# A change to a kernel

A Trainium2 kernel in raw Bass. Each change is traced through the code before it is run; then its result is given, and at the end why.

## The inputs

From the reference program:

~~~python
D_MODEL = 1024
BATCH = 1
SEQ = 256
DEPTH = 2
CTX_LEN = 256
GRID_W = 64
N_BRANCH = 3
BRANCH_W = D_MODEL // 2
RET_HEADS = 4
RET_DK = BRANCH_W // RET_HEADS
DIFF_HEADS = 4
DIFF_DV = BRANCH_W // DIFF_HEADS
DIFF_DQK = DIFF_DV // 2
MLP_GROUPS = 4
MLP_GW = BRANCH_W // MLP_GROUPS
CHUNK = 128
RET_CHUNK = 128
Q_BLOCK = 128
ROPE_BASE = 10000.0
EPS = 1e-6
KV_SIZES = (BRANCH_W, BRANCH_W, BRANCH_W, BRANCH_W)
REST_SIZES = (BRANCH_W,) * 7 + (N_BRANCH * D_MODEL,)
IN_SIZES = KV_SIZES + REST_SIZES
KV_COLS = 4 * BRANCH_W
IN_COLS = KV_COLS + 7 * BRANCH_W + N_BRANCH * D_MODEL
HEAD_DIM = 64
SB_HEADS = 8
FOX_HEADS = 8
DSA_HEADS = 8
DSA_KV_HEADS = 2
DSA_GROUP = DSA_HEADS // DSA_KV_HEADS
IDX_HEADS = 4
IDX_DIM = 64
BRANCH_WIDTH = SB_HEADS * HEAD_DIM
D_FF = 4 * D_MODEL
ROPE_THETA = 500000.0
ROT_DIM = HEAD_DIM // 4
TOPK_MAX = 256
NORM_EPS = 1e-6
COL_TOTAL = sum(COL_SIZES)
COL_SPLITS = tuple(sum(COL_SIZES[:i + 1]) for i in range(len(COL_SIZES) - 1))
def setup_inputs(seed=0):
    out = dict(first_inputs(seed))
    for name, value in second_inputs(seed + 1).items():
        if name != "x":
            out[name + "_2"] = value
    return out
def setup_inputs(seed=0):
    import zlib
    import numpy as np
    out = dict(_drawn_inputs(seed))
    spreads = {}
    factors = {'diff_lambda_k': 4.013, 'g_mix_2': 2.68, 'g_final_2': 2.712}
    for name, (base, spread) in spreads.items():
        noise = np.random.default_rng([zlib.crc32(name.encode()), seed]).standard_normal(out[name].shape)
        drawn = base * np.exp(spread * noise) if base else spread * noise
        out[name] = jnp.asarray(drawn.astype(out[name].dtype))
    for name, factor in factors.items():
        out[name] = (out[name] * factor).astype(out[name].dtype)
    return out
~~~

## The kernel

This version passes the check below. Parts that the changes do not touch are left out, as marked.

~~~python
import math
from contextlib import ExitStack, contextmanager
import numpy as np
import concourse.bass as bass
from concourse import mybir
F32, F32R, BF16, I32 = mybir.dt.float32, mybir.dt.float32r, mybir.dt.bfloat16, mybir.dt.int32
ACT, ALU, AX = mybir.ActivationFunctionType, mybir.AluOpType, mybir.AxisListType
P = 128
D = 1024
S = 256
TT = S // P
KT = D // P
CH = 512
SLAB_K = 2
MODZ, MODW, MODN = 8, 3, 256
SLOTS = 4
DEPTH = 2
W = 512
# ... lines 19 to 27 left out
PART = 32
PAIRS = H2 // 2
IN1 = 11 * W + 3 * D
QA, KA, VA, QB, KB, VB, FL, QC, KC, VC, QI, KI, WI, GL = np.cumsum(
    [0, W, W, W, W, W, W, NF, W, 128, 128, 256, 64, NI]).tolist()
IN2 = GL + 3 * D
RK, RV, DKc, DV, RQ, RG, DQ, DG, MU, MV, MG = (i * W for i in range(11))
# ... lines 35 to 37 left out
    def __call__(self, sem, n=1):
# ... lines 39 to 53 left out
def constants():
    p = np.arange(P)
    tok = np.arange(S, dtype=np.float32)
    rows, cols = (np.arange(S) // 64).astype(np.float32), (np.arange(S) % 64).astype(np.float32)
# ... lines 58 to 61 left out
        both = np.stack([np.cos(ang), np.sin(ang)], axis=1).astype(np.float32)
# ... lines 63 to 73 left out
    parts = dict(
        ident=np.eye(P, dtype=np.float32), pick=pick.reshape(P, -1), rope_r=angles(DK1), rope_d=angles(DH), reach=reach,
# ... lines 76 to 100 left out
def build(nc, g, out):
# ... lines 102 to 111 left out
    with ExitStack() as ctx:
        def sem(name):
            return ctx.enter_context(nc.semaphore(name))
# ... lines 115 to 132 left out
        tT = sb("tT", [P, 4, H1, S])
# ... lines 134 to 139 left out
        h_pairs = [[buf[:, 2 * q:2 * q + 2] for q in range(KT // 2)] for buf in (hhi, hlo)]
# ... lines 141 to 151 left out
        normed = sb_at("normed", [P, TT, D], F32, place["o"] + D * 4)
        cb = place["at"]
        state = sb("state", [P, H1, 2, DK1])
        cdkT = sb("cdkT", [P, H1, S])
# ... lines 156 to 173 left out
        modT = sb("modT", [P, 2, KT, 2])
# ... lines 175 to 179 left out
        ident, later, every, upto = cst["ident"], cst["later"], cst["every"], cst["upto"]
# ... lines 181 to 232 left out
        g_banks = ctx.enter_context(nc.psum_tensor("G", [P, 4, CH], F32))
        a_banks = ctx.enter_context(nc.psum_tensor("A", [P, 4, CH], F32))
        G = [g_banks[:, i] for i in range(4)]
        A = [a_banks[:, i] for i in range(4)]
# ... lines 237 to 240 left out
        HB_FIRST = [A[0], A[3], A[3], A[3]]
# ... lines 242 to 268 left out
        projected, evacuated, out_projected, out_evacuated = (sem(n) for n in (
            "projected", "evacuated", "out_projected", "out_evacuated"))
# ... lines 271 to 273 left out
        rms_ready, norm_ready, h_turned, h_high, h_split = (sem(n) for n in (
            "rms_ready", "norm_ready", "h_turned", "h_high", "h_split"))
# ... lines 276 to 280 left out
        roped, turned, turned_copied = sem("roped"), sem("turned"), sem("turned_copied")
        state_v, state_sum, state_copied = sem("state_v"), sem("state_sum"), sem("state_copied")
        ret_scores, ret_weights, ret_cross, cross_read, ret_out, ret_read = (sem(n) for n in (
            "ret_scores", "ret_weights", "ret_cross", "cross_read", "ret_out", "ret_read"))
        diff_scores, diff_max, diff_exp, diff_mixed, diff_aT, diff_out, diff_read = (sem(n) for n in (
            "diff_scores", "diff_max", "diff_exp", "diff_mixed", "diff_aT", "diff_out", "diff_read"))
# ... lines 287 to 293 stand in the diff
        branch_out, merged = sem("branch_out"), sem("merged")
        idx_dots, idx_relu, idx_summed = (sem(n) for n in ("idx_dots", "idx_relu", "idx_summed"))
        forget_in, forget_exp, forget_log, forget_ready, cum_out, cum_copied = (sem(n) for n in (
# ... lines 297 to 309 left out
        N_FIRST = sizes["ident"] + sizes["pick"]
# ... lines 311 to 323 left out
        GATE_HOMES = [RK, RQ, DKc, DQ, RV, DV]
# ... lines 325 to 332 left out
        def _(sp):
            w = Tally(sp)
            def slab(mat, row, col, slot, n=CH):
                sp.wait_ge(lo_ready, w(lo_ready))
                src = mat[bass.ds(row, SLAB_K * P), bass.ds(col, n)].rearrange("(k p) n -> p k n", p=P)
                sp.dma_start(raw[:, slot, :, 0:n], src).then_inc(raw_full[slot], 16)
# ... lines 339 to 345 left out
            def mod_slab():
# ... lines 347 to 350 left out
                if i < 4 * SLOTS:
                    h, part = divmod(q, 2)
                    src = flat["w_mod"][part * D // 2:(part + 1) * D // 2, h * D + c * MODN:h * D + (c + 1) * MODN]
                    if i >= MODZ:
                        sp.wait_ge(mod_used, w(mod_used))
                    sp.dma_start(modz[:, i % MODZ], src.rearrange("(k p) n -> p k n", p=P)).then_inc(modz_full[i % MODZ], 16)
                else:
                    src = flat["w_mod"][l * D + q * SLAB_K * P:l * D + (q + 1) * SLAB_K * P, c * CH:(c + 1) * CH]
                    src = src.rearrange("(k p) n -> p k n", p=P)
                    if i >= 4 * SLOTS + MODW:
                        sp.wait_ge(modw_used, w(modw_used))
                    sp.dma_start(modw[:, i % MODW], src).then_inc(modw_full[i % MODW], 16)
# ... lines 363 to 446 left out
        def _(act):
            w = Tally(act)
            def link(ins):
                ins.then_inc(act_step, 1)
                act.wait_ge(act_step, w(act_step))
            def split(slot, n=CH):
                act.wait_ge(raw_full[slot], w(raw_full[slot], 16))
                act.activation(whi[:, slot, :, 0:n], raw[:, slot, :, 0:n], ACT.Copy).then_inc(hi_ready, 1)
# ... lines 455 to 460 left out
            def evacuate(p, dst, func, scale=None, n=CH, beside=None):
                split_chunk_but_last(n, beside)
                for t in range(TT):
                    act.wait_ge(projected, w(projected))
                    act.activation(dst[t], G[2 * p + t][:, 0:dst[t].shape[-1]], func, scale=1.0 if scale is None else scale[t])\
                       .then_inc(evacuated, 1)
                split(SLOTS - 1, n)
                if beside is not None:
                    beside(SLOTS - 1)
# ... lines 470 to 486 left out
            def columns(dst, c):
                return [dst[:, t, bass.ds(c, CH)] for t in range(TT)]
# ... lines 489 to 493 left out
            def turned_high(scale, shift, banks=HB, quarters=range(4), high=h_pairs[0]):
                for q in quarters:
                    act.wait_ge(h_turned, w(h_turned))
# ... lines 497 to 502 left out
                    ins.then_inc(h_high, 1)
# ... lines 504 to 507 left out
            def copy_turned(dsts, scales):
                for n, (dst, scale) in enumerate(zip(dsts, scales)):
                    act.wait_ge(turned, w(turned))
                    act.activation(dst, A[n % 4][:, 0:dst.shape[-1]], ACT.Copy, scale=scale).then_inc(turned_copied, 1)
            def split_high(dsts, bank=0):
                for n, dst in enumerate(dsts, bank):
                    act.wait_ge(split_turned, w(split_turned))
                    act.activation(dst, A[n % 4][:], ACT.Copy).then_inc(split_hi, 1)
# ... lines 516 to 531 left out
            def square_sum(src, t, n):
                part = ss[:, 2 * n + t:2 * n + t + 1]
                act.activation(junk[:, n * CH:(n + 1) * CH], src, ACT.Square, accum_out=part).then_inc(squared, 1)
# ... lines 535 to 553 left out
            def merge(more, in_first, final=False, beside=None, first=0, edge=None):
# ... lines 555 to 582 left out
                for n in range(D // CH):
                    act.wait_ge(weights_used, w(weights_used))
                    split(2 * n)
                    for t in range(TT):
                        act.wait_ge(projected, w(projected))
                        act.activation(oproj[:, t, n * CH:(n + 1) * CH], G[2 * n + t][:], ACT.Copy).then_inc(out_evacuated, 1)
# ... lines 589 to 602 left out
            def mod_copy():
                act.wait_ge(mod_used, w(mod_used, SLOTS))
                act.activation(modrow[:], A[2][:, 0:MODN], ACT.Copy).then_inc(mod_copied, 1)
            def first_chunks():
                def next_split(n):
                    act.wait_ge(weights_used, w(weights_used))
                    split(n % SLOTS)
# ... lines 610 to 622 left out
                for n in (4, 5, 6):
                    next_split(n)
                mod_copy()
# ... lines 626 to 634 stand in the diff
                for c, col in enumerate((RK, RQ, DKc)):
                    for t in range(TT):
                        act.wait_ge(projected, w(projected))
                        act.activation(z[:, t, col:col + W], (G[0:2], G[2:4], A[0:2])[c][t][:], ACT.Copy).then_inc(evacuated, 1)
                    split((13 + c) % SLOTS)
            for n, (is_x, l, full) in enumerate(PASSES):
# ... lines 641 to 658 left out
                elif n == 2:
                    evacuate(0, columns(z, RK), ACT.Copy)
# ... lines 661 to 666 left out
                heads_dst = [((cdkT[:] if a == 2 and not is_x else tT[:, a])[:, 2 * b:2 * b + 2], DH ** -0.5 if a == 3 else 1.0)
                             for a in range(4) for b in range(2)]
                def copy_heads(g):
                    act.wait_ge(turned, w(turned))
                    dst, scale = heads_dst[g]
                    act.activation(dst.rearrange("p h s -> p (h s)"), A[g % 2][:], ACT.Copy, scale=scale).then_inc(turned_copied, 1)
                def beside_rv(s):
                    copy_heads(s)
                def beside_dv(s):
# ... lines 676 to 685 stand in the diff
                        decays((s + 2,), l)
                    elif s == SLOTS - 2:
# ... lines 688 to 693 left out
                elif n == 2:
                    evacuate(1, columns(z, RV), ACT.Copy)
                if n == 0:
                    act.wait_ge(evacuated, 2 * TT + 3 * TT)
# ... lines 698 to 704 left out
                def copy_states():
                    for b, bank in enumerate(STATE_BANKS[n]):
                        act.wait_ge(state_sum, w(state_sum))
                        act.activation(state[:, 2 * b:2 * b + 2].rearrange("p h d n -> p (h d n)"), bank[:], ACT.Copy,
# ... lines 709 to 711 left out
                elif n == 2:
                    evacuate(0, columns(z, DKc), ACT.Copy)
# ... lines 714 to 721 left out
                else:
                    evacuate(1, columns(z, DQ) if full else ctx_values, ACT.Copy, beside=beside_dq if full else beside_ctx_dv)
                if n == 0:
# ... lines 725 to 731 stand in the diff
                late_dst = [columns(z, c) for c in LATE + GATE_HOMES]
                if n == 0:
# ... lines 734 to 743 left out
                for h in range(H1):
# ... lines 745 to 756 left out
                    for t in range(TT):
                        act.wait_ge(diff_out, w(diff_out))
                        act.activation(o[:, 2, t, h * P:(h + 1) * P], G[t][:, 0:P], ACT.Copy).then_inc(diff_read, 1)
# ... lines 760 to 763 left out
                def silu(c):
                    act.activation(z[:, :, c:c + W], z[:, :, c:c + W], ACT.Silu).then_inc(gates_ready, 1)
                def sigmoid(c):
                    home = z[:, :, GATE_HOMES[c]:GATE_HOMES[c] + W]
                    act.activation(home, home, ACT.Sigmoid).then_inc(gates_ready, 1)
# ... lines 769 to 790 left out
                def beside_merge(u):
# ... lines 792 to 797 left out
                    if u == 2 and n < 2:
                        act.wait_ge(stream_scale, w(stream_scale))
                        for t in range(TT):
                            act.activation(normed[:, t], (cx if is_x else x)[:, t], ACT.Copy, scale=rstd[:, t:t + 1]).then_inc(norm_ready, 1)
# ... lines 802 to 824 left out
            def layer(l):
# ... lines 826 to 828 left out
                if l == 0:
                    for q in range(4):
                        act.wait_ge(h_turned, w(h_turned))
# ... lines 832 to 834 left out
                        ins.then_inc(h_high, 1)
# ... lines 836 to 856 left out
                def copy_weights(j):
                    act.wait_ge(sm_turned, w(sm_turned))
                    act.activation(tmp[:, j % 2, 1], PAIR[j % 2][:, :, 0:3 * P], ACT.Copy).then_inc(sm_copied, 1)
# ... lines 860 to 867 left out
                def outputs_high(j):
                    grp, q = divmod(j // 2, 2)
                    act.wait_ge(heads_out, w(heads_out))
                    act.activation(two_kt(ohi[:, grp], 4)[q], OUT[q][:], ACT.Copy).then_inc(split_hi, 1)
# ... lines 872 to 926 left out
                def squared_high(j):
                    for n in range(2):
                        act.wait_ge(ff_sq, w(ff_sq))
                        act.activation(squares_hi[j % 2][:, 2 * n:2 * n + 2], squares_of(j, n), ACT.Copy).then_inc(split_hi, 1)
                def step(j):
# ... lines 932 to 939 left out
                    else:
                        for n, pair in enumerate(UP_PAIRS):
                            act.wait_ge(up_done, w(up_done))
                            act.activation(frelu[:, n].rearrange("p (b s) -> p b s", b=2), pair[:, :, S:2 * S], ACT.Copy)                               .then_inc(up_copied, 1)
# ... lines 944 to 963 left out
                for t in range(TT):
# ... lines 965 to 972 left out
                    act.activation(x[:, t, 0:CH], frelu[:, t], ACT.Copy, scale=rstd[:, t:t + 1]).then_inc(out_scaled, 1)
# ... lines 974 to 978 left out
        def _(dve):
            w = Tally(dve)
            def link(ins):
                ins.then_inc(dve_step, 1)
                dve.wait_ge(dve_step, w(dve_step))
            def norm(src):
                dve.wait_ge(rms_ready, w(rms_ready))
                link(dve.reciprocal(rstd[:, 0:TT], rms[:, 0:TT]))
                for t in range(TT):
                    dve.tensor_scalar(normed[:, t], src[:, t], rstd[:, t:t + 1], None, ALU.mult).then_inc(norm_ready, 1)
            def stream_low(n, quarters):
                a = 0 if PASSES[n][0] else 1
                turned_low(lambda k: modT[:, 1, k, a:a + 1], lambda k: modT[:, 0, k, a:a + 1], HB_FIRST if n == 0 else HB_EDGE,
                           quarters, h_ctx_pairs if n == 2 else h_pairs)
            def turned_low(scale, shift, banks=HB, quarters=range(4), pairs=h_pairs):
                for q in quarters:
                    high, low = pairs[0][q], pairs[1][q]
                    dve.wait_ge(h_high, w(h_high))
                    parts = [(k, banks[q][:, (k % 2) * S:(k % 2 + 1) * S]) for k in range(2 * q, 2 * q + 2)]
                    if shift is not None:
# ... lines 999 to 1002 left out
                        ins = dve.tensor_tensor(low, both, high.bitcast(F32), ALU.subtract)
                    else:
                        for k, part in parts:
# ... lines 1006 to 1011 stand in the diff
            mods = {"n": 0}
            def mod_accs(c):
                return [(a, A[2 + a], modacc[:, a]) for a in range(2)] if c < 6 else [(0, A[c - 4], modacc[:, c - 6])]
            def mod_slab():
                i = mods["n"]
                mods["n"] += 1
                c, q = divmod(i, SLOTS)
# ... lines 1019 to 1033 left out
            def mod_slabs(count):
                for _ in range(count):
                    mod_slab()
# ... lines 1037 to 1051 left out
            def first_shift_scale(q):
                ks = slice(2 * q, 2 * q + 2)
                rows = A[2][:, MODN:MODN + 4 * KT].rearrange("p (c k a) -> p c k a", c=2, a=2)[:, :, ks]
# ... lines 1055 to 1068 left out
            def first_tile(l, b):
                dve.wait_ge(tile_turned, w(tile_turned))
                for q in range(2 * b, 2 * b + 2):
# ... lines 1072 to 1077 left out
                    ins.then_inc(h_split, 1)
            def second_tile_low(l):
                for q in range(4):
                    dve.wait_ge(h_high, w(h_high))
# ... lines 1082 to 1084 left out
                    ins.then_inc(h_split, 1)
# ... lines 1086 to 1104 left out
            def residual(src, splits):
                dve.wait_ge(gate_in, w(gate_in, 16))
                dve.wait_ge(h_split, splits)
# ... lines 1108 to 1120 left out
            def split_low(dst_hi, dst_lo, banks=A):
                for n, (hi, lo) in enumerate(zip(dst_hi, dst_lo)):
                    dve.wait_ge(split_hi, w(split_hi))
                    dve.tensor_tensor(lo, banks[n % len(banks)][:], hi.bitcast(F32), ALU.subtract).then_inc(split_lo, 1)
# ... lines 1125 to 1134 left out
            def turn_merged(part, n):
                dve.wait_ge(merged, w(merged, 3 * TT))
                home = a_banks[:, 2 * n:2 * n + 2].rearrange("p a (b t s) -> p (a b) t s", b=2, t=TT)
                for i in range(P // PART):
                    for j in range(P // PART):
                        rows, feats = slice(i * PART, (i + 1) * PART), slice(j * PART, (j + 1) * PART)
# ... lines 1141 to 1174 left out
            def decay_rates():
# ... lines 1176 to 1188 left out
                dve.tensor_tensor(lg[:].rearrange("p l d h -> p (l d h)"), t1, acc, ALU.subtract).then_inc(lg_ready, 1)
# ... lines 1190 to 1195 left out
            def lambdas():
                dve.wait_ge(lam_exp, w(lam_exp))
                for l in range(DEPTH):
                    start = 0.8 - 0.6 * math.exp(-0.3 * l)
                    link(dve.tensor_tensor(nlam[:, l:l + 1], lam[:, 2 * l + 1:2 * l + 2], lam[:, 2 * l:2 * l + 1], ALU.subtract))
                    link(dve.tensor_scalar(nlam[:, l:l + 1], nlam[:, l:l + 1], -start, None, ALU.add))
            def angles():
# ... lines 1203 to 1209 left out
                link(dve.tensor_scalar(ang[:, 3], ang[:, 3], big, None, ALU.subtract))
                turn = [6.28125, 0.00193500518798828125, 2 * math.pi - 6.28125 - 0.00193500518798828125]
                src = ang[:, 1]
                for c in turn:
                    link(dve.scalar_tensor_tensor(ang[:, 2], ang[:, 3], -c, src, ALU.mult, ALU.add))
                    src = ang[:, 2]
# ... lines 1216 to 1220 left out
            dve.wait_ge(params_in, w(params_in, 16))
            for n, (is_x, l, full) in enumerate(PASSES):
# ... lines 1223 to 1230 stand in the diff
                            dve.wait_ge(dve_step, w(dve_step))
                def decays(heads, l):
# ... lines 1233 to 1237 left out
                if n > 0:
                    stream_low(n, (None, (2, 3), (2, 3), (3,))[n])
                if n == 0:
                    dve.wait_ge(h_split, SLOTS)
                    mod_slabs(4)
# ... lines 1243 to 1246 left out
                def state_values():
                    dve.wait_ge(reach_ready, w(reach_ready))
                    for h in range(H1):
                        for t in range(TT):
                            dst = e[:, h % 2, t, h // 2 * 2 * DK1:]
                            for d in range(2):
                                ins = dve.tensor_scalar(dst[:, d * DK1:(d + 1) * DK1],
                                                        z[:, t, RV + h * DK1:RV + (h + 1) * DK1],
                                                        reachv[:, 2 * t, d, h:h + 1], None, ALU.mult)
                        ins.then_inc(state_v, 1)
                def state_values_from_bank():
                    homes = z[:, :, RQ:RQ + 4 * W].rearrange("p b (a n) -> p b a n", a=2)
                    dve.wait_ge(reach_ready, w(reach_ready))
                    for t in range(TT):
                        values = G[2 + t][:].rearrange("p (b a n) -> p b a n", b=2, a=2)
                        for d in range(2):
                            at = (t * 2 + d) * DK1
# ... lines 1264 to 1278 stand in the diff
                    decays((0, 1), l)
                    sum_rows(0)
                    decays((2, 3), l)
                    other_constants()
                    mod_slabs(4)
# ... lines 1284 to 1286 left out
                dve.wait_ge(evacuated, w(evacuated, 2 * TT if n < 3 else 0))
                if is_x:
                    for c, (col, heads, table) in enumerate(((RK, H1, rope_r), (RQ, H1, rope_r), (DKc, 2 * H1, rope_d),
                                                             (DQ, 2 * H1, rope_d))):
                        v = z[:, :, col:col + W].rearrange("p t (h c n) -> p t h c n", h=heads, c=2)
                        for t in range(TT):
                            dve.wait_ge(rope_in, w(rope_in))
                            cos, sin = (table[:, t, a].unsqueeze(1).to_broadcast([P, heads, W // 2 // heads]) for a in range(2))
                            x1, x2 = (G[2 * (c % 2) + t][:].rearrange("p (h c n) -> p h c n", h=heads, c=2)[:, :, a] for a in range(2))
                            s1, s2 = (rtmp[:, 2 * t + a, 0:W // 2].rearrange("p (h n) -> p h n", h=heads) for a in range(2))
# ... lines 1297 to 1300 left out
                            link(dve.scalar_tensor_tensor(x2, x2, factor, cos, ALU.mult, ALU.mult))
                            dve.tensor_tensor(v[:, t, :, 0], x1, s2, ALU.subtract)
                            dve.tensor_tensor(v[:, t, :, 1], x2, s1, ALU.add).then_inc(rope_done, 1)
# ... lines 1304 to 1315 stand in the diff
                        dve.wait_ge(modT_ready, w(modT_ready))
                        angles()
                    if n == 3:
# ... lines 1319 to 1321 left out
                    dve.wait_ge(evacuated, w(evacuated, 2 * TT))
                else:
                    dve.wait_ge(evacuated, w(evacuated, 5 * TT))
                    state_values()
                    dve.wait_ge(state_sum, w(state_sum, 2))
                    dve.wait_ge(evacuated, w(evacuated, TT))
# ... lines 1328 to 1336 stand in the diff
                    if i < H1:
                        dve.wait_ge(ret_scores, w(ret_scores))
                        dve.tensor_tensor(e[:, i % 2, 0], A[i % 2][:], decay[:, i], ALU.mult).then_inc(ret_weights, 1)
                    if n == 0:
# ... lines 1341 to 1344 left out
                        if i < H1:
                            mod_slabs(2)
# ... lines 1347 to 1386 left out
                def turn_weights():
                    homes = aT[:, :, 0:nk].rearrange("p t (b n) -> p t b n", n=P)
                    mixed = e[:, :, 0, 0:nk].rearrange("p t (b n) -> p t b n", n=P)
                    for i in range(P // PART):
                        for j in range(P // PART):
                            rows, keys = slice(i * PART, (i + 1) * PART), slice(j * PART, (j + 1) * PART)
# ... lines 1393 to 1435 left out
                for b, gate in ((0, RG), (2, DG), (1, MG)):
                    dve.wait_ge(gates_ready, w(gates_ready))
                    dve.tensor_tensor(o[:, b], o[:, b], z[:, :, gate:gate + W], ALU.mult).then_inc(branches_ready, 1)
# ... lines 1439 to 1457 left out
            def turn_heads(dst, col, blocks, width):
                for i in range(P // PART):
                    for j in range(P // PART):
                        rows, feats, at = slice(i * PART, (i + 1) * PART), slice(j * PART, (j + 1) * PART), j * PART % width
# ... lines 1462 to 1464 left out
            def layer(l):
# ... lines 1466 to 1475 left out
                dve.wait_ge(evacuated, w(evacuated, 2 * TT + 3 * TT))
# ... lines 1477 to 1489 left out
                for a, col in enumerate((QA, KA)):
                    dve.wait_ge(evacuated, w(evacuated, TT))
# ... lines 1492 to 1499 left out
                for a, col in enumerate((QB, KB), 2):
                    dve.wait_ge(evacuated, w(evacuated, TT))
# ... lines 1502 to 1506 left out
                dve.wait_ge(evacuated, w(evacuated, TT))
# ... lines 1508 to 1543 left out
                dve.tensor_tensor(negc[2 * PART:], negr[2 * PART:], negm[2 * PART:], ALU.subtract).then_inc(cum_copied, 1)
# ... lines 1545 to 1569 left out
                def turn_own(i, first, last):
                    own, home = (tmp[:, i % 2, a].rearrange("p b (n s) -> p (b n) s", n=3) for a in range(2))
                    for m in range(first, last):
                        rows, keys = (slice(q * PART, (q + 1) * PART) for q in divmod(m, P // PART))
# ... lines 1574 to 1576 left out
                for i in range(PAIRS + 2):
                    bank, own = PAIR[i % 2], tmp[:, i % 2]
                    if i < PAIRS:
# ... lines 1580 to 1583 left out
                        dve.tensor_tensor(parts[:, 0], own[:, 0], parts[:, 1].bitcast(F32), ALU.subtract).then_inc(sb_soft, 1)
# ... lines 1585 to 1635 left out
                def squared_low(j):
                    for n in range(2):
                        dve.wait_ge(split_hi, w(split_hi))
                        dve.tensor_tensor(squares_lo[j % 2][:, 2 * n:2 * n + 2], squares_of(j, n),
                                          squares_hi[j % 2][:, 2 * n:2 * n + 2].bitcast(F32), ALU.subtract).then_inc(split_lo, 1)
# ... lines 1641 to 1689 left out
        def _(pe):
# ... lines 1691 to 1695 left out
            def slab(banks, hi, lo, s, n=CH, tiles=TT, ready=projected, fresh=False, slot=None, free=None):
                pe.wait_ge(lo_ready, w(lo_ready))
                if fresh:
                    pe.wait_ge(h_split, w(h_split))
# ... lines 1700 to 1719 left out
            def turn_heads(blocks):
                count = (len(blocks) + 1) // 2
                for n in range(count):
                    if n >= 4:
                        pe.wait_ge(turned_copied, w(turned_copied))
# ... lines 1725 to 1727 left out
                    ins.then_inc(turned, 1)
                pe.wait_ge(turned_copied, w(turned_copied, min(count, 4)))
# ... lines 1730 to 1741 left out
            def turn_tokens(src, banks, quarters):
                for q in quarters:
# ... lines 1744 to 1747 left out
                    ins.then_inc(h_turned, 1)
# ... lines 1749 to 1754 left out
            def turn_second_tile():
                for q in range(4):
# ... lines 1757 to 1760 left out
                    ins.then_inc(h_turned, 1)
            def chunk_by_tile():
# ... lines 1763 to 1768 left out
                for s in range(2):
                    pe.wait_ge(lo_ready, w(lo_ready))
                    pe.wait_ge(h_split, w(h_split))
# ... lines 1772 to 1774 left out
                pe.wait_ge(h_split, w(h_split))
                part(0, 2)
                for s in range(SLOTS - 1):
                    pe.wait_ge(h_split, w(h_split, 2 if s == 0 else 1))
# ... lines 1779 to 1781 left out
                pe.wait_ge(h_split, w(h_split))
# ... lines 1783 to 1846 left out
            def mod_slab(bank):
                i = mods["n"]
                mods["n"] += 1
                c, q = divmod(i, SLOTS)
                pe.wait_ge(modz_full[i % MODZ], w(modz_full[i % MODZ], 16))
                h, part = divmod(q, 2)
# ... lines 1853 to 1857 left out
            def mod_turn(bank, src):
                turned_rows = bank[:, MODN:MODN + 4 * KT].rearrange("p (h q j a) -> p j q h a", h=2, j=2, a=2)
                for j in range(2):
                    ins = pe.matmul(turned_rows[:, j], src[:, j * P:(j + 1) * P], pick[:], start=True, stop=True, skip_group_check=True)
                ins.then_inc(mod_turned, 1)
            def first_chunks():
                def part(n, c, s, t, between=False):
                    bank = (G[0:2], G[2:4], A[0:2])[c][t]
                    for kk in range(SLAB_K):
# ... lines 1867 to 1869 left out
                        cols = slice(t * P, (t + 1) * P)
# ... lines 1871 to 1878 left out
                def next_turn(s):
                    if s > 0:
                        pe.wait_ge(modT_ready, w(modT_ready))
                    pe.wait_ge(mod_copied, w(mod_copied))
# ... lines 1883 to 1895 stand in the diff
                next_turn(0)
                turn_tokens(normed, HB_FIRST, (1,))
                spare_turns(16, lambda r: normed[:, 0, r % 8 * P:(r % 8 + 1) * P])
                for n, (c, s) in enumerate(QUARTERS):
                    pe.wait_ge(lo_ready, w(lo_ready))
                    if c == 0:
                        pe.wait_ge(h_split, w(h_split))
# ... lines 1903 to 1910 left out
                    if c == 0 and 0 < s < SLOTS - 1:
                        turn_tokens(normed, HB_FIRST, (s + 1,))
                        next_mods(SLOTS)
            def turn_rows(used, rows=2):
                pe.wait_ge(modw_used, w(modw_used, used))
                for a in range(rows):
                    for j in range(CH // P):
                        ins = pe.transpose(A[2 + a][:, j * P:(j + 1) * P], modacc[:, a, j * P:(j + 1) * P], ident)
# ... lines 1919 to 1966 left out
            for n, (is_x, l, full) in enumerate(PASSES):
                if n == 0:
                    first_chunks()
                elif n < 3:
                    pe.wait_ge(h_split, w(h_split, 2))
                    turn_tokens(normed, HB_EDGE, (2, 3))
                else:
                    pe.wait_ge(h_split, w(h_split))
                    turn_tokens(normed, HB_EDGE, (3,))
                if n < 3:
                    pe.sem_inc(evacuated, 2 * TT)
                h = h_ctx_pairs if n == 2 else h_pairs
                if n == 0:
                    w(evacuated, 3 * TT)
                for c in range(2 if n > 0 else 0):
                    if n in (1, 2):
                        pe.wait_ge(out_evacuated, w(out_evacuated, TT))
                    pe.wait_ge(evacuated, w(evacuated, TT))
                    for s in range(SLOTS):
                        slab(G[2 * c:2 * c + 2], *h, s, fresh=c == 0 and s >= 2, ready=rope_in if is_x else projected)
                def sum_states():
                    for h in range(H1):
                        pe.wait_ge(state_v, w(state_v))
                        for t in range(TT):
                            values = e[:, h % 2, t, h // 2 * 2 * DK1:(h // 2 + 1) * 2 * DK1] if full else z[:, h // 2, (RQ, DQ)[h % 2]:(RQ, DQ)[h % 2] + W].rearrange(
                                "p (t n) -> p t n", t=TT)[:, t]
                            ins = pe.matmul(STATE_BANKS[n][h // 2][:, h % 2 * 2 * DK1:(h % 2 + 1) * 2 * DK1],
                                            z[:, t, RK + h * DK1:RK + (h + 1) * DK1], values, start=t == 0, stop=t == TT - 1)
                        if h % 2 == 1:
                            ins.then_inc(state_sum, 1)
                def turn_group(bank, blocks):
                    for b, (c, h) in enumerate(blocks):
                        for t in range(TT):
                            ins = pe.transpose(bank[:, b * S + t * P:b * S + (t + 1) * P], z[:, t, c + h * P:c + (h + 1) * P], ident)
                    ins.then_inc(turned, 1)
                def head_group(g):
                    if g >= 2:
                        pe.wait_ge(turned_copied, w(turned_copied))
                    c = (RK, RQ, DKc, DQ)[g // 2]
                    turn_group(A[g % 2], [(c, g % 2 * 2), (c, g % 2 * 2 + 1)])
                def beside_values(c, s):
# ... lines 2008 to 2014 stand in the diff
                if n == 2:
                    chunk(G[0:2], *h, free=evacuated)
                    pe.wait_ge(x_updated, w(x_updated))
                    sum_states()
                    pe.wait_ge(evacuated, w(evacuated, TT))
                    for s in range(SLOTS):
                        slab(G[2:4], *h, s)
                        if s == 0:
                            pe.wait_ge(norm_ready, w(norm_ready, TT))
                            pe.wait_ge(state_copied, w(state_copied))
# ... lines 2025 to 2036 stand in the diff
                        banks = G[2 * (c % 2):2 * (c % 2) + 2]
                        pe.wait_ge(rope_done, w(rope_done, TT))
                        if n == 1 and c == 0:
                            pe.wait_ge(x_updated, w(x_updated))
                        for s in range(SLOTS):
                            slab(banks, *h_pairs, s, ready=rope_in if c < 2 else projected)
# ... lines 2043 to 2047 left out
                else:
                    for c in range(1, 4):
                        pe.wait_ge(evacuated, w(evacuated, TT))
                        for s in range(SLOTS):
                            slab(G[2 * (c % 2):2 * (c % 2) + 2], *h_pairs, s)
                            beside_values(c, s)
                            if (c, s) in ((1, 1), (3, 0)):
                                turn_rows(SLOTS)
# ... lines 2056 to 2062 stand in the diff
                    if n == 0 and i == 1:
                        pe.wait_ge(state_copied, w(state_copied, 2))
                    if i < H1:
# ... lines 2066 to 2080 left out
                    if i == 0:
                        pe.wait_ge(evacuated, w(evacuated, 2 * TT))
# ... lines 2083 to 2086 left out
                    if i >= 1:
# ... lines 2088 to 2091 left out
                        for t in range(TT):
                            for j in range(TT):
                                ins = pe.matmul(G[h % 2][:, t * P:(t + 1) * P], e[:, h % 2, 0, j * S + t * P:j * S + (t + 1) * P],
                                                z[:, j, RV + h * DK1:RV + (h + 1) * DK1], start=j == 0, stop=j == TT - 1)
# ... lines 2096 to 2098 left out
                if is_x:
                    pe.wait_ge(diff_heads, w(diff_heads))
# ... lines 2101 to 2149 left out
            def layer(l):
                pe.sem_inc(evacuated, 2 * TT)
                pe.wait_ge(evacuated, w(evacuated, TT))
# ... lines 2153 to 2161 left out
                for c in range(len(SECOND)):
                    p = (c + 1) % 2
                    pe.wait_ge(evacuated, w(evacuated, TT))
# ... lines 2165 to 2169 left out
                def rows(h):
# ... lines 2171 to 2177 left out
                pe.wait_ge(evacuated, w(evacuated, 2 * TT))
# ... lines 2179 to 2206 left out
                def head_values(j):
# ... lines 2208 to 2210 left out
                    for s in range(TT):
                        for b in range(2):
                            col = (VA + (2 * p + b) * DH, VB + (2 * p + b) * DH, VC + p // 2 * DH)[grp]
# ... lines 2214 to 2284 left out
                def up(j, slabs, fresh=False):
                    for s in slabs:
                        pe.wait_ge(lo_ready, w(lo_ready))
                        if fresh:
                            pe.wait_ge(h_split, w(h_split))
# ... lines 2290 to 2372 left out
~~~

## The check

Each version is built for the chip and then run in the instruction-level simulator with its race detector on. The run must end, and the outputs must be finite and agree with the reference within bounds. A version can fail by a data race, a semaphore race, a deadlock, NaN or inf, wrong values, a read of memory that it has not written, or a refusal by the build. The simulator fills memory that was never written with NaN and refuses most reads of bytes that still belong to an earlier tile.

## Change 1, to the kernel above

~~~diff
--- before.py
+++ after.py
@@ -287,7 +287,7 @@
         mlp_vn, mlp_mixed = sem("mlp_vn"), sem("mlp_mixed")
         stream_scale = sem("stream_scale")
         weights_turned = sem("weights_turned")
-        diff_heads = sem("diff_heads")
+        diff_heads, ret_heads, ctx_heads = sem("diff_heads"), sem("ret_heads"), sem("ctx_heads")
         branches_ready = sem("branches_ready")
         late_projected, late_evacuated, gates_ready = sem("late_projected"), sem("late_evacuated"), sem("gates_ready")
         split_turned, split_hi, split_lo = sem("split_turned"), sem("split_hi"), sem("split_lo")
@@ -626,9 +626,10 @@
                 quarter(2)
                 act.dma_start(const[:, N_FIRST:], g["p_const"][:, N_FIRST:]).then_inc(consts_in, 16)
                 tables(0)
-                for n in (7, 8, 9):
+                for n in (7, 8):
                     next_split(n)
                 mod_copy()
+                next_split(9)
                 quarter(3)
                 for n in (10, 11, 12):
                     next_split(n)
@@ -676,10 +677,6 @@
                     for g in ((4,), (5,), (6, 7), ())[s]:
                         copy_heads(g)
                 def beside_ctx_dv(s):
-                    if 0 < s < SLOTS - 1:
-                        act.wait_ge(turned, w(turned))
-                        act.activation(cdkT[:, 2 * s - 2:2 * s].rearrange("p h s -> p (h s)"), A[2 - s][:], ACT.Copy)\
-                           .then_inc(turned_copied, 1)
                     stream_high(3, (s,)) if s < SLOTS - 1 else None
                 def beside_dq(s):
                     if s < SLOTS - 2:
@@ -725,7 +722,7 @@
                     act.wait_ge(lam_dot, w(lam_dot))
                     act.activation(lam[:], lam[:], ACT.Exp).then_inc(lam_exp, 1)
                 if full:
-                    evacuate(0, columns(z, RV), ACT.Copy, beside=beside_rv)
+                    evacuate(0, columns(z, RV), ACT.Copy, beside=beside_rv if n < 3 else None)
                     evacuate(1, columns(z, DV) if is_x else ctx_values, ACT.Copy, beside=None if is_x else beside_dv)
                     if n == 0:
                         act.dma_start(x[:], g["x"][0].rearrange("(t p) d -> p t d", p=P)).then_inc(x_in, 16)
@@ -1006,6 +1003,16 @@
                             ins = dve.scalar_tensor_tensor(low[:, k % 2], part, scale(k), high[:, k % 2].bitcast(F32),
                                                            ALU.mult, ALU.subtract)
                     ins.then_inc(h_split, 1)
+            def first_stream_low():
+                dve.wait_ge(h_turned, w(h_turned))
+                for k in range(2):
+                    part = slice(k * S, (k + 1) * S)
+                    ins = dve.tensor_scalar(A[1][:, part], A[1][:, part], modT[:, 1, k, 1:2], modT[:, 0, k, 1:2],
+                                            ALU.mult, ALU.add)
+                link(ins)
+                dve.wait_ge(h_high, w(h_high))
+                dve.tensor_tensor(h_pairs[1][0], A[1].rearrange("p (k s) -> p k s", k=2), h_pairs[0][0].bitcast(F32),
+                                  ALU.subtract).then_inc(h_split, 1)
             def token_scale():
                 dve.wait_ge(rms_ready, w(rms_ready))
                 dve.reciprocal(rstd[:, 0:TT], rms[:, 0:TT]).then_inc(rstd_ready, 1)
@@ -1223,8 +1230,10 @@
                 if n == 0:
                     for q in range(SLOTS):
                         first_shift_scale(q)
-                        stream_low(0, (q,))
-                        if q == 0:
+                        if q > 0:
+                            stream_low(0, (q,))
+                        else:
+                            first_stream_low()
                             decay_rates()
                             dve.memset(modG[:], 0.0)
                             dve.memset(modsum[:], 0.0).then_inc(dve_step, 1)
@@ -1264,15 +1273,27 @@
                             reach = reachv[:, 2 * t, d].rearrange("p (b a) -> p b a", a=2).unsqueeze(3)
                             ins = dve.tensor_tensor(homes[:, :, :, at:at + DK1], values, reach.to_broadcast([P, 2, 2, DK1]), ALU.mult)
                     ins.then_inc(state_v, H1)
+                def turn_block(home, col, m):
+                    rows, feats = (slice(q * PART, (q + 1) * PART) for q in divmod(m, P // PART))
+                    return dve.transpose(home[feats].rearrange("p h (t s) -> p t h s", t=TT)[:, :, :, rows],
+                                         z[rows, :, col:col + W].rearrange("p t (h f) -> p t h f", f=P)[:, :, :, feats])
+                def turn_retention_heads(a):
+                    for m in range(16):
+                        ins = turn_block(tT[:, a], (RK, RQ)[a], m)
+                    ins.then_inc(ret_heads, 1)
                 if n == 2:
                     residual(x, 3 * SLOTS)
                     decays((0,), l)
                     dve.wait_ge(evacuated, w(evacuated, 4 * TT))
                     state_values_from_bank()
                     norm(x)
+                    dve.wait_ge(evacuated, w(evacuated, TT))
+                    for m in range(16):
+                        ins = turn_block(cdkT, DKc, m)
+                    ins.then_inc(ctx_heads, 1)
                     dve.wait_ge(state_sum, w(state_sum, 2))
                     stream_low(3, (0, 1, 2))
-                    w(evacuated, 2 * TT)
+                    w(evacuated, TT)
                     continue
                 if n == 0:
                     dve.wait_ge(tables_in, w(tables_in, 16 * N_TABLE[l]))
@@ -1304,12 +1325,15 @@
                         dve.wait_ge(rope_done, w(rope_done, TT))
                         if n == 3 and c == 0:
                             decays((2,), l)
+                        if n == 3 and c == 0:
+                            turn_retention_heads(0)
                         if n == 1 and c == 2:
                             mod_slabs(1)
                             sum_rows(4)
-                        mod_slabs((1, 2, 2, 2)[c] if n == 1 else (0, 0, 2, 6)[c])
+                        mod_slabs((1, 2, 2, 2)[c] if n == 1 else (0, 2, 2, 4)[c])
                         if n == 3 and c == 2:
                             decays((3,), l)
+                            turn_retention_heads(1)
                     if n == 1:
                         sum_rows(5)
                         shift_scale(mod_rows(2, 4), 1).then_inc(modT_ready, 1)
@@ -1328,9 +1352,7 @@
                 def turn_diff_heads(part):
                     for m in range(DEALT[part], DEALT[part + 1]):
                         a, col = ((2, DKc), (3, DQ))[m // 16]
-                        rows, feats = (slice(q * PART, (q + 1) * PART) for q in divmod(m % 16, 4))
-                        ins = dve.transpose(tT[feats, a].rearrange("p h (t s) -> p t h s", t=TT)[:, :, :, rows],
-                                            z[rows, :, col:col + W].rearrange("p t (h f) -> p t h f", f=P)[:, :, :, feats])
+                        ins = turn_block(tT[:, a], col, m % 16)
                     if part == H1 - 1:
                         ins.then_inc(diff_heads, 1)
                 for i in range(H1 + 1):
@@ -1883,13 +1905,16 @@
                     mod_turn(A[2], modrow)
                 def spare_turns(count, src):
                     for r in range(count):
-                        pe.transpose(A[1][:, r % 4 * P:(r % 4 + 1) * P], src(r), ident)
+                        pe.transpose(G[0][:, r % 4 * P:(r % 4 + 1) * P], src(r), ident)
                 pe.wait_ge(silu_c, w(silu_c))
                 pe.wait_ge(ident_in, w(ident_in, 16))
                 for _ in range(SLOTS - 1):
                     next_mods(1)
                     spare_turns(4, lambda r: ident)
                 pe.wait_ge(norm_ready, w(norm_ready, TT))
+                for k in range(2):
+                    for t in range(TT):
+                        pe.transpose(A[1][:, k * S + t * P:k * S + (t + 1) * P], normed[:, t, k * P:(k + 1) * P], ident)
                 turn_tokens(normed, HB_FIRST, (0,))
                 next_mods(1)
                 spare_turns(4, lambda r: ident)
@@ -2008,7 +2033,8 @@
                     if c == 2:
                         if s == 0 and n == 0:
                             pe.wait_ge(decay_built, w(decay_built, H1))
-                        head_group(s)
+                        if n < 3:
+                            head_group(s)
                     if c == 3 and not is_x:
                         for g in ((4,), (5,), (6, 7), ())[s]:
                             head_group(g)
@@ -2025,12 +2051,10 @@
                         elif s < SLOTS - 1:
                             if s == 1:
                                 pe.wait_ge(state_copied, w(state_copied))
-                            turn_group(A[2 - s], [(DKc, 2 * s - 2), (DKc, 2 * s - 1)])
                             if s == 2:
                                 pe.wait_ge(h_split, w(h_split))
                         if s < SLOTS - 1:
                             turn_tokens(normed, HB_EDGE, (s,))
-                    pe.wait_ge(turned_copied, w(turned_copied, 2))
                     continue
                 elif is_x:
                     for c in range(4):
@@ -2056,7 +2080,11 @@
                 if n == 0:
                     pe.wait_ge(rows_summed, w(rows_summed, 2))
                 rkT, rqT, dkT, dqT = (tT[:, a] for a in range(4))
-                pe.wait_ge(turned_copied, w(turned_copied, 2))
+                if n < 3:
+                    pe.wait_ge(turned_copied, w(turned_copied, 2))
+                else:
+                    pe.wait_ge(ret_heads, w(ret_heads, 2))
+                    pe.wait_ge(ctx_heads, w(ctx_heads))
                 if n == 0:
                     sum_states()
                 for i in range(H1 + 1):
~~~

### Trace

1. The hunks in order.
- 287: new semaphores `ret_heads`, `ctx_heads`.
- 626: ACT `next_split(9)` moves behind `mod_copy()`; `weights_used`, `mod_used`, `A[2]`.
- 676: pass 2's ACT copies `A[2 - s]` to `cdkT` go, with two `turned` waits and two `turned_copied` increments.
- 725: `beside_rv` is dropped for n = 3.
- 1006: new `first_stream_low`: `A[1]`, `modT`, `h_pairs`, `h_turned`, `h_high`, `h_split`.
- 1223: q = 0 of pass 0 calls it.
- 1264: `turn_block`, `turn_retention_heads`; pass 2's DVE transposes `z` at `DKc` into `cdkT`; `evacuated` 2·TT is split into TT + TT.
- 1304: pass 3's DVE writes `tT[:, 0]`, `tT[:, 1]`; `mod_slabs` (0, 0, 2, 6) becomes (0, 2, 2, 4).
- 1328: `turn_diff_heads` uses `turn_block`.
- 1883: spare turns go to `G[0]`; four new transposes go to `A[1]`.
- 2008: `head_group(s)` only for n < 3.
- 2025: pass 2's `turn_group(A[2 - s], ...)` and the final `turned_copied` wait go.
- 2056: pass 3's PE waits on `ret_heads`, `ctx_heads`.

2. `h_turned` in pass 0 on PE. The four transposes into `A[1]` carry no increment. `turn_tokens(normed, HB_FIRST, (0,))` follows and raises `h_turned` to 1. The Trainium skill, "TensorE: Matmul & The Clock Gate", states that matmuls start and end in program order, and a transpose is a matmul. So `h_turned >= 1` covers the `A[1]` writes. DVE's `dve.wait_ge(h_turned, w(h_turned))` is its first printed wait on that semaphore, value 1, which is the right increment.

3. The contents of `A[1]`. Column k·256 + t·128 holds `normed[:, t, k*128:(k+1)*128]` transposed: k = 0, t = 0 at 0..127; k = 1, t = 1 at 384..511. DVE slices `k * S:(k + 1) * S`, the same split as `parts` in `turned_low`. It uses scale `modT[:, 1, k, 1:2]` and shift `modT[:, 0, k, 1:2]`, so a = 1. `stream_low` takes a = 1 when `PASSES[n][0]` is false. The values of `PASSES` are not printed, but pass 0 uses the non-rope `first_chunks` with `projected`, which fits. Each instruction has one PSUM tensor input and fp32 writes, which is legal.

4. Who else touches `A[1]` meanwhile? ACT's quarter 0 reads `HB_FIRST[0]`, `A[0]`, a different bank. The sixteen spare turns after `turn_tokens(..., (1,))` wait on nothing, and they now land in `G[0]`. The first projection into `A[0:2]` is chunk c = 2, issued after a c = 0 part that waited `pe.wait_ge(h_split, w(h_split))`. The first increment of `h_split` is the new subtract, the last DVE access of `A[1]`. `link(ins)` orders the in-place scale before the subtract, and `dve.wait_ge(h_high, ...)` orders `h_pairs[0][0]`.

5. `G[0]` as scrap. The later projections into `G[0]` are on PE, after the spare turns in program order. Their `start` flag is in lines left out. No reader of `G[0]` runs before `projected`.

6. `modT` before the new reads. `first_shift_scale(0)` precedes on DVE as it preceded `stream_low(0, (0,))`. Whether it ends in a link is in lines 1055 to 1068, left out. The Trainium skill, "VectorE: DVE Perf Modes", warns that a same-engine scalar read needs a semaphore. The new code reads `modT` before the `h_high` wait, whereas the old code read it after. This stays open as a possible race.

7. ACT reorder. `mod_copy` waits `mod_used` += 4, produced by PE's `next_mods(SLOTS)` at c = 0, s = 2. Does PE need split 9 before that? Then ACT would block in `mod_copy` while PE waits on `lo_ready`. The first stretch runs splits 4, 5, 6 and then `mod_copy`. The stretches are spaced three splits per quarter: 7, 8, 9, then 10, 11, 12. `QUARTERS` is not printed. With three chunks per s, the entry (0, 2) is n = 6 and (0, 1) is n = 3. Both need only splits below 9, so `next_mods` is issued before slab 9 is needed. Split 9 waits on `weights_used` for slab 5, which does not depend on the copy. No cycle shows.

8. Counts of `turned` and `turned_copied`. In pass 2 `turned` loses two increments on PE and two waits on ACT, and `turned_copied` loses two increments on ACT and one wait for 2 on PE. Pass 3 loses four `head_group` and four `copy_heads`. PE's waits there were g = 2, g = 3 and the final 2, which total 4, and all of them go. `beside_dv` is not used when `is_x`. The tallies agree.

9. `evacuated` on DVE in pass 2. The wait for 4·TT covers PE's `sem_inc(evacuated, 2 * TT)`, the RK evacuation and RV's share. The next TT is `evacuate(0, columns(z, DKc), ACT.Copy)`, so the new wait covers both writes of `z` at `DKc`. Could later increments from PE meet it? Pass 3 has no `sem_inc` (`if n < 3`), and ACT increments in order. The sum 4 + 1 + 1 equals the old 4 + 2.

10. The write of `cdkT` in pass 2. Earlier readers are pass 1's diff scores on PE, which precede pass 2's projections that DVE waited on through `evacuated`. The shape is home `[32, 4, 256]` to `p t h s` = `[32, 2, 4, 32]`, matching the source `[32, 2, 4, 32]`. For m = 5 both slices are 32..63; for m = 15 both are 96..127; sixteen blocks fill it, unscaled as before. Pass 3's rope overwrites `z` at `DKc` on DVE. The links in the c = 0 rope, and the `rope_done` waits, complete after the transposes on that queue.

11. Removed waits in pass 2. `turn_tokens(normed, HB_EDGE, (s,))` formerly sat behind transposes into `A[1]`, `A[0]`. `HB_EDGE` is not printed. With no ACT copies from those banks left, `pe.wait_ge(turned_copied, ...)` had nothing else to guard. One loss remains: pass 3's ACT writes. ACT's last DKc reader role moves to DVE, and pass 3 writes `DKc` from DVE as well, so no cross-engine edge is needed there.

12. Pass 3's `tT[:, 0]` after c = 0. `dve.wait_ge(rope_done, w(rope_done, TT))` precedes it, so the roped RK is complete. `tT[:, 1]` at c = 2 reads RQ, roped at c = 1. Earlier readers of `tT` are pass 1's matmuls, ordered through `rope_in`. Whether `tT` shares bytes with a pass 3 weight or `modw` buffer is in lines left out; the writes now come several chunks earlier. `heads_dst` scales only a = 3, so 1.0 is kept.

13. Does anything overwrite `z` at RK or RQ while DVE transposes? The late evacuations into `GATE_HOMES` follow PE's late projections, which come after `pe.wait_ge(ret_heads, w(ret_heads, 2))` as far as the printed order goes. `ret_heads` gets two increments and one wait for 2; `ctx_heads` gets one and one.

14. `mod_slabs` totals 8 both ways. Two slabs move from c = 3 to c = 1; they wait on `modw` loads, whose slots DVE itself frees. The accumulators `A[c - 4]` and their earlier users are partly left out. The removed head groups used `A[0]`, `A[1]`, which only frees banks.

15. Weighing. No printed line yields a certain fault. The counts balance in steps 8, 9 and 13. The open points are the `modT` read of step 6, the earlier `tT` writes of step 12 and the moved slabs of step 14, each resting on unprinted lines. The riskiest new access is DVE's in-place work on `A[1]`, closed by `dve.wait_ge(h_turned, w(h_turned))` before it and the `h_split` increment after it. The forecast is a pass, with a data race the likeliest alternative.

Verdict before the run: it passes the check (chance of passing: 62 in 100).

### Result

The version passed the check. It also gave the right result on a Trainium2 chip.

## Why change 1 passed

A near version failed with a data race:

~~~text
PsumBankConflict: PSUM bank conflict (core 0): DVE READ(A) and the earlier Activation READ(A) both use PSUM bank 4, partitions 0-31, and nothing orders them: the earlier instruction is Activation instruction #10 and engine DVE is only synchronized with Activation instructions through #8.
Prior Instruction I-1445 : ACT Activation wait:S[h_turned]>=1 out=[dt.float32r@hparts_63_set:[[4096, 128], [1, 256]]] in=[dt.float32@A_set:[[2048, 128], [1, 256]], dt.float32@modT_101_set+1:[[32, 128], [1, 1]], dt.float32@modT_101_set+17:[[32, 128], [1, 1]], 0] func=ActivationFunctionType.Identity 
[cut]
~~~

From that version to this one:

~~~diff
--- before.py
+++ after.py
@@ -1008,5 +1008,5 @@
                 for k in range(2):
                     part = slice(k * S, (k + 1) * S)
-                    ins = dve.tensor_scalar(A[1][:, part], HB_FIRST[0][:, part], modT[:, 1, k, 1:2], modT[:, 0, k, 1:2],
+                    ins = dve.tensor_scalar(A[1][:, part], A[1][:, part], modT[:, 1, k, 1:2], modT[:, 0, k, 1:2],
                                             ALU.mult, ALU.add)
                 link(ins)
@@ -1913,4 +1913,7 @@
                     spare_turns(4, lambda r: ident)
                 pe.wait_ge(norm_ready, w(norm_ready, TT))
+                for k in range(2):
+                    for t in range(TT):
+                        pe.transpose(A[1][:, k * S + t * P:k * S + (t + 1) * P], normed[:, t, k * P:(k + 1) * P], ident)
                 turn_tokens(normed, HB_FIRST, (0,))
                 next_mods(1)
~~~

The weak place is quarter 0 of pass 0, where ACT's high half and DVE's scale-and-shift both start on `h_turned >= 1`, with nothing ordering one against the other. `first_stream_low` runs its `tensor_scalar` before `dve.wait_ge(h_high, w(h_high))`.

The near version read `HB_FIRST[0][:, part]` there, which is `A[0]`. The message names that pair: an Activation READ(A) with `wait:S[h_turned]>=1` and a DVE READ(A), unordered, in PSUM bank 4. Bank 4 is likely `A[0]`, coming after the four banks of `g_banks`.

The rule is in the message, and the Trainium skill, "PSUM — Partial Sum Buffer", agrees: two engines may not use one bank and quadrant at once, even when both only read. In the original kernel `turned_low` reads the same bank, protected by `dve.wait_ge(h_high, w(h_high))` ahead of the read.

This version gives DVE its own copy. The four new transposes fill `A[1]`, and DVE works in place on `A[1][:, part]` while ACT reads `A[0]`. These transposes precede `turn_tokens(normed, HB_FIRST, (0,))` on PE, and matmuls complete in program order, so DVE's `h_turned` wait covers them. The spare turns moved to `G[0]`, so they no longer write `A[1]` during DVE's work.

The trace in hindsight. Step 4 decided it: ACT reads `A[0]`, DVE works in `A[1]`, and the spare turns go to `G[0]`. Step 2 supplied the order.

The numbers of steps 3 and 10 recount correctly: k = 1, t = 1 is 384..511, m = 5 is 32..63 and m = 15 is 96..127. Step 11 is false in one clause, "ACT's last DKc reader role moves to DVE": in pass 2 the reader of `z` at `DKc` was PE's `turn_group`, and ACT only copied the banks `A[2 - s]` to `cdkT`. The role moves from PE to DVE, and the step's conclusion, that no cross-engine edge is needed between that read and pass 3's DVE writes, stands.

Steps 3, 5, 6, 7, 11, 12 and 14 rested on left-out lines; step 7 guessed the order of `QUARTERS`. The pass, with the right chip result, settles the `modT` read, the earlier `tT` writes and the moved slabs for these inputs.

To carry over. When a VectorE read of PSUM is moved ahead of the wait that ordered it after a ScalarE read, check that the two engines now use different banks, since two reads of one bank and quadrant also conflict. Then check that no other engine writes the new bank in that window.
